# A change to a kernel

A Trainium2 kernel in Tile for eight cores. Each change is traced through the code before it is run; then its result is given, and at the end why.

## The reference

~~~python
import jax, jax.numpy as jnp
from jax import lax
import numpy as np
D_MODEL = 1024
BATCH = 1
SEQ = 512
DEPTH = 1
DEC_BATCH = 1
DEC_SEQ = 1024
PAST_LEN = 128
N_FOURIER_GROUPS = 4
FOURIER_GROUP_DIM = 128
FOURIER_WIDTH = N_FOURIER_GROUPS * FOURIER_GROUP_DIM
N_RET_HEADS = 8
RET_QK_DIM = 64
RET_V_DIM = 128
RET_QK_WIDTH = N_RET_HEADS * RET_QK_DIM
RET_V_WIDTH = N_RET_HEADS * RET_V_DIM
CHUNK = 128
ROPE_THETA = 10000.0
D_FF = 2816
CONV_WIDTH = 3
NORM_EPS = 1e-6
GN_EPS = 1e-5
IN_SPLITS = [FOURIER_WIDTH, RET_QK_WIDTH, RET_QK_WIDTH, RET_V_WIDTH, RET_V_WIDTH, D_MODEL, D_MODEL]
IN_WIDTH = sum(IN_SPLITS)
kernel_name = "hybrid_fnet_retention_convglu_encoder"
def rms_norm(x, g):
    xf = x.astype(jnp.float32)
    y = xf * lax.rsqrt(jnp.mean(xf * xf, axis=-1, keepdims=True) + NORM_EPS)
    return (y * g.astype(jnp.float32)).astype(x.dtype)
def rotary(x):
    s, d = x.shape[1], x.shape[-1]
    inv = ROPE_THETA ** (-jnp.arange(0, d, 2, dtype=jnp.float32) / d)
    ang = jnp.arange(s, dtype=jnp.float32)[:, None] * inv[None, :]
    cos = jnp.cos(ang)[None, :, None, :]
    sin = jnp.sin(ang)[None, :, None, :]
    xf = x.astype(jnp.float32)
    x1, x2 = xf[..., : d // 2], xf[..., d // 2:]
    return jnp.concatenate([x1 * cos - x2 * sin, x1 * sin + x2 * cos], axis=-1)
def fourier_mix(f):
    b, s, _ = f.shape
    fg = f.reshape(b, s, N_FOURIER_GROUPS, FOURIER_GROUP_DIM).astype(jnp.float32)
    y = jnp.fft.fft2(fg, axes=(1, 3), norm="ortho").real
    return y.reshape(b, s, FOURIER_WIDTH).astype(f.dtype)
def retention_direction(q, k, v, log_gamma, include_diag):
    b, s, h, dk = q.shape
    dv = v.shape[-1]
    n_chunks = s // CHUNK
    def chunks(t):
        return t.reshape(b, n_chunks, CHUNK, h, t.shape[-1]).transpose(1, 0, 3, 2, 4)
    qc, kc, vc = chunks(q), chunks(k), chunks(v)
    pos = jnp.arange(CHUNK, dtype=jnp.float32)
    diff = pos[:, None] - pos[None, :]
    mask = (diff >= 0) if include_diag else (diff > 0)
    inner_decay = jnp.where(mask[None], jnp.exp(log_gamma[:, None, None] * jnp.maximum(diff, 0.0)[None]), 0.0)
    q_decay = jnp.exp(log_gamma[:, None] * (pos + 1.0)[None])[..., None]
    k_decay = jnp.exp(log_gamma[:, None] * (CHUNK - 1.0 - pos)[None])[..., None]
    chunk_decay = jnp.exp(log_gamma * CHUNK)[:, None, None]
    def step(state, inp):
        qi, ki, vi = inp
        scores = jnp.einsum('bhqd,bhkd->bhqk', qi, ki) * inner_decay
        o = jnp.einsum('bhqk,bhke->bhqe', scores, vi) + jnp.einsum('bhqd,bhde->bhqe', qi * q_decay, state)
        state = chunk_decay * state + jnp.einsum('bhkd,bhke->bhde', ki * k_decay, vi)
        return state, o
    s0 = jnp.zeros((b, h, dk, dv), jnp.float32)
    _, o = lax.scan(step, s0, (qc, kc, vc))
    return o.transpose(1, 0, 3, 2, 4).reshape(b, s, h, dv)
def bidirectional_retention(q, k, v, g, decay_logit):
    b, s = q.shape[0], q.shape[1]
    log_gamma = jax.nn.log_sigmoid(decay_logit.astype(jnp.float32))
    qr = rotary(q) * (RET_QK_DIM ** -0.5)
    kr = rotary(k)
    vf = v.reshape(b, s, N_RET_HEADS, RET_V_DIM).astype(jnp.float32)
    o_fwd = retention_direction(qr, kr, vf, log_gamma[0], True)
    o_bwd = retention_direction(qr[:, ::-1], kr[:, ::-1], vf[:, ::-1], log_gamma[1], False)[:, ::-1]
    o = o_fwd + o_bwd
    mu = jnp.mean(o, axis=-1, keepdims=True)
    var = jnp.mean(jnp.square(o - mu), axis=-1, keepdims=True)
    o = (o - mu) * lax.rsqrt(var + GN_EPS)
    return o.reshape(b, s, RET_V_WIDTH).astype(v.dtype) * jax.nn.silu(g)
def encoder_layer(x, norm1_g, w_in, w_four_proj, w_ret_proj, w_out, ret_decay_logit,
                  norm2_g, w_up, conv_w, conv_b, w_down):
    b, s, _ = x.shape
    u = rms_norm(x, norm1_g)
    proj = u @ w_in
    f, q, k, v, g_ret, g_a, g_b = jnp.split(proj, list(np.cumsum(IN_SPLITS[:-1])), axis=-1)
    branch_a = fourier_mix(f) @ w_four_proj
    q = q.reshape(b, s, N_RET_HEADS, RET_QK_DIM)
    k = k.reshape(b, s, N_RET_HEADS, RET_QK_DIM)
    branch_b = bidirectional_retention(q, k, v, g_ret, ret_decay_logit) @ w_ret_proj
    merged = jax.nn.sigmoid(g_a) * branch_a + jax.nn.sigmoid(g_b) * branch_b
    x = x + merged @ w_out
    u2 = rms_norm(x, norm2_g)
    h_gate, h_val = jnp.split(u2 @ w_up, 2, axis=-1)
    hp = jnp.pad(h_gate, ((0, 0), (1, 1), (0, 0)))
    h_conv = hp[:, :-2] * conv_w[0] + hp[:, 1:-1] * conv_w[1] + hp[:, 2:] * conv_w[2] + conv_b
    x = x + (jax.nn.gelu(h_conv, approximate=False) * h_val) @ w_down
    return x
def setup_float32(seed: int = 0) -> dict:
    key = jax.random.key(0)
    ks = jax.random.split(key, 16)
    f32 = jnp.float32
    gamma0 = 1.0 - 2.0 ** (-5.0 - np.arange(N_RET_HEADS, dtype=np.float32))
    logit0 = jnp.asarray(np.log(gamma0 / (1.0 - gamma0)).astype(np.float32))
    decay_logit = logit0[None, None, :] + 0.05 * jax.random.normal(ks[7], (DEPTH, 2, N_RET_HEADS), f32)
    return {
        "x_prompt": jax.random.normal(ks[0], (BATCH, SEQ, D_MODEL), f32),
        "x_sample": jax.random.normal(ks[1], (DEC_BATCH, DEC_SEQ, D_MODEL), f32),
        "norm1_g": 1.0 + 0.02 * jax.random.normal(ks[2], (DEPTH, D_MODEL), f32),
        "w_in": jax.random.normal(ks[3], (DEPTH, D_MODEL, IN_WIDTH), f32) * D_MODEL ** -0.5,
        "w_four_proj": jax.random.normal(ks[4], (DEPTH, FOURIER_WIDTH, D_MODEL), f32) * FOURIER_WIDTH ** -0.5,
        "w_ret_proj": jax.random.normal(ks[5], (DEPTH, RET_V_WIDTH, D_MODEL), f32) * RET_V_WIDTH ** -0.5,
        "w_out": jax.random.normal(ks[6], (DEPTH, D_MODEL, D_MODEL), f32) * D_MODEL ** -0.5,
        "ret_decay_logit": decay_logit,
        "norm2_g": 1.0 + 0.02 * jax.random.normal(ks[8], (DEPTH, D_MODEL), f32),
        "w_up": jax.random.normal(ks[9], (DEPTH, D_MODEL, 2 * D_FF), f32) * D_MODEL ** -0.5,
        "conv_w": jax.random.normal(ks[10], (DEPTH, CONV_WIDTH, D_FF), f32) * CONV_WIDTH ** -0.5,
        "conv_b": 0.01 * jax.random.normal(ks[11], (DEPTH, D_FF), f32),
        "w_down": jax.random.normal(ks[12], (DEPTH, D_FF, D_MODEL), f32) * D_FF ** -0.5,
        "final_norm_g": 1.0 + 0.02 * jax.random.normal(ks[13], (D_MODEL,), f32),
    }
def reference_float32(x_prompt, x_sample, norm1_g, w_in, w_four_proj, w_ret_proj, w_out, ret_decay_logit,
              norm2_g, w_up, conv_w, conv_b, w_down, final_norm_g):
    def trunk(x):
        for l in range(DEPTH):
            x = encoder_layer(x, norm1_g[l], w_in[l], w_four_proj[l], w_ret_proj[l], w_out[l],
                              ret_decay_logit[l], norm2_g[l], w_up[l], conv_w[l], conv_b[l], w_down[l])
        return rms_norm(x, final_norm_g)
    y_prompt = trunk(x_prompt)
    y_sample = trunk(x_sample)
    return (y_prompt, y_sample)
_drawn_inputs = setup_float32
def setup_float32(seed=0):
    import zlib
    import numpy as np
    out = dict(_drawn_inputs(seed))
    spreads = {}
    factors = {'norm1_g': 3.409, 'norm2_g': 4.077, 'conv_b': 23.395, 'final_norm_g': 7.509}
    for name, (base, spread) in spreads.items():
        noise = np.random.default_rng([zlib.crc32(name.encode()), seed]).standard_normal(out[name].shape)
        drawn = base * np.exp(spread * noise) if base else spread * noise
        out[name] = __import__('jax').numpy.asarray(drawn.astype(out[name].dtype))
    for name, factor in factors.items():
        out[name] = (out[name] * factor).astype(out[name].dtype)
    return out
def setup_inputs():
    return {k: jnp.asarray(v).astype(jnp.bfloat16) for k, v in setup_float32(0).items()}
def reference(**inputs):
    out = reference_float32(**{k: v.astype(jnp.float32) for k, v in inputs.items()})
    return jax.tree.map(lambda v: v.astype(jnp.bfloat16), out)
~~~

## The kernel

This version passes the check below. Parts that the changes do not touch are left out, as marked.

~~~python
import math
import ml_dtypes
import numpy as np
import concourse.bass as bass
import concourse.tile as tile
from concourse import mybir
from concourse.libnrt import (
    PhysicalAddress,
    get_dma_mask_from_physical,
    logical_to_physical_core_id,
)
BF = mybir.dt.bfloat16
F32 = mybir.dt.float32
I32 = mybir.dt.int32
AF = mybir.ActivationFunctionType
OP = mybir.AluOpType
AX = mybir.AxisListType
NCOL = 1542
PB = 2
SB = 516
XN = 1584
XPB = 16
XSB = 544
def input_shard_spec():
    return {"ret_decay_logit": (None, None, ("core_a", "core_b", "hbm"))}
def _tables():
    t = {}
    inv = 10000.0 ** (-np.arange(0, 64, 2, dtype=np.float64) / 64)
    ang = np.arange(1024)[:, None] * inv[None, :]
    c, s = np.cos(ang), np.sin(ang)
    rope = np.concatenate([c, -s, s], axis=1)
    t["rope"] = rope.reshape(8, 128, 96).transpose(1, 0, 2).astype(ml_dtypes.bfloat16)
    a = 2 * np.pi * ((np.arange(256)[:, None] * np.arange(512)[None, :]) % 512) / 512
    tab = np.stack([np.cos(a), -np.sin(a)], 0).reshape(2, 2, 128, 512)
    t["fs"] = tab.transpose(2, 0, 1, 3).astype(ml_dtypes.bfloat16)
    p1 = 2 * np.pi * np.arange(512) / 1024
    p2 = 2 * np.pi * np.arange(256) / 512
    tw = np.concatenate(
        [np.cos(p1).reshape(4, 128), np.cos(p2).reshape(2, 128), np.sin(p1).reshape(4, 128), np.sin(p2).reshape(2, 128)], 0
    )
    t["tw"] = tw.T.astype(np.float32)
    a = 2 * np.pi * ((np.arange(128)[:, None] * np.arange(128)[None, :]) % 128) / 128
    cc, ss = np.cos(a) / math.sqrt(128), np.sin(a) / math.sqrt(128)
    t["ch"] = np.concatenate(
        [cc[:, 64:65], cc[:, 0:32], 0 * ss[:, 64:65], ss[:, 0:32], cc[:, 32:33], cc[:, 32:64], -ss[:, 32:33], ss[:, 32:64]], 1
    ).astype(ml_dtypes.bfloat16)
    j = np.arange(128)[:, None].astype(np.float64)
    i = np.arange(128)[None, :].astype(np.float64)
    eq = np.where(j < 64, i + 1, 128 - i)
    pos = np.concatenate([eq, np.maximum(i - j, 0), np.maximum(j - i, 0), 127 - j, j], 1)
    t["pos"] = pos.astype(ml_dtypes.bfloat16)
    t["pair4"] = (np.equal.outer(np.arange(128) % 32, np.arange(128) % 32) / 1024).astype(np.float32)
    t["pair"] = (np.equal.outer(np.arange(128) % 64, np.arange(128) % 64) / 1024).astype(np.float32)
    mk = np.zeros((128, 2, 2, 66))
    mk[np.arange(65), 0, 0, np.arange(1, 66)] = 1
    mk[127, 0, 1, 0] = 1
    mk[np.arange(63, 128), 1, 0, np.arange(65)] = 1
    mk[0, 1, 1, 65] = 1
    t["mk"] = mk.reshape(128, 264).astype(ml_dtypes.bfloat16)
    t["id"] = np.eye(128).astype(ml_dtypes.bfloat16)
    return t
def _a2a_masks(src_phys, dst_phys):
    taken = 0
    out = {}
    order = sorted(range(8), key=lambda r: bin(get_dma_mask_from_physical(src_phys, dst_phys[r])).count("1"))
    for r in order:
        free = get_dma_mask_from_physical(src_phys, dst_phys[r]) & ~taken
        es = [e for e in range(16) if free >> e & 1][:2]
        assert len(es) == 2
        m = sum(1 << e for e in es)
        taken |= m
        out[r] = m
    return out
def kernel(tc: tile.TileContext, ins: dict, outs: list) -> None:
    nc = tc.nc
    tabs = {k: nc.inline_tensor(v, name="tab_" + k) for k, v in _tables().items()}
    x_p, x_s = ins["x_prompt"], ins["x_sample"]
    w_in = ins["w_in"]
    with (
        tc.sbuf_pool(name="big", bufs=1) as big,
        tc.psum_pool(name="ps", bufs=1) as ps,
    ):
        A1, A2, BB, CC = 0, 49920, 49920 + 90112, 49920 + 90112 + 49152
        cnt = [0]
        def at(off, shape, dt, name):
            return big.tile(shape, dt, name=name, offset=off)
        class Bump:
            def __init__(self, off, end):
                self.off, self.end = off, end
            def __call__(self, shape, dt, name):
                n = int(np.prod(shape[1:])) * mybir.dt.size(dt)
                n = (n + 31) // 32 * 32
                t = at(self.off, shape, dt, name)
                self.off += n
                assert self.off <= self.end, (name, self.off, self.end)
                return t
        def mm():
            cnt[0] += 1
            return ps.tile([128, 512], F32, name=f"mm{cnt[0]}", tag="mm", bufs=8)
        def tr():
            return mm()[:].bitcast(BF).rearrange("p (a b) -> p a b", b=128)
        c = Bump(CC, CC + 23456)
        ident = c([128, 128], BF, "ident")
        ones = c([128, 128], BF, "ones")
        vecs = c([128, 113], F32, "vecs")
        xo = c([128, 8, 196], BF, "xo")
        uo = c([128, 8, 196], BF, "uo")
        sgr = c([128, 8, 196], BF, "sgr")
        ta = c([128, 8, 196], BF, "ta")
        tb = c([128, 8, 196], BF, "tb")
        yrecv = c([128, 4, 196], BF, "yrecv")
        rrecv = c([128, 8, 196], BF, "rrecv")
        small = c([128, 128], F32, "small")
        onesf = c([128, 128], F32, "onesf")
        mcol = c([128, 1], BF, "mcol")
        nhalf = c([128, 4], F32, "nhalf")
        nexp = c([128, 2], F32, "nexp")
        dg = c([128, 196], BF, "dg")
        lgb = c([128, 2], BF, "lgb")
        xT = at(A1, [128, 8, XN], BF, "xT")
        sq8 = [at(A1 + 25344 + 4096 * i, [128, 8, 256], BF, f"sq8_{i}") for i in range(3)]
        sq4 = [at(A1 + 37632 + 3072 * i, [128, 4, 256], BF, f"sq4_{i}") for i in range(2)]
        sq2 = [at(A1 + 39680 + 3072 * i, [128, 2, 256], BF, f"sq2_{i}") for i in range(2)]
        sqsum = at(A1 + 43776, [128, XN], BF, "sqsum")
        a = Bump(A2, A2 + 90112)
        o_raw = a.off
        a.off += 2048
        wqk = a([128, 8, 128], BF, "wqk")
        wv = a([128, 8, 128], BF, "wv")
        qq = at(o_raw, [128, 12, 128], BF, "qq")
        zk = at(o_raw + 3072, [128, 12, 64], BF, "zk")
        o_t = a.off
        wfT = a([128, 8, 128], BF, "wfT")
        vrows = a([128, 128], BF, "vrows")
        vrows1 = a([128, 128], BF, "vrows1")
        chn = a([128, 66], BF, "chn")
        mk = a([128, 132], BF, "mk")
        kf0 = a([128, 12, 128], BF, "kf0")
        kb0 = a([128, 12, 128], BF, "kb0")
        wall = a([128, 8, 322], BF, "wall")
        fsT = a([128, 2, 2, 512], BF, "fsT")
        lhsC = a([128, 6, 128], BF, "lhsC")
        lhsS = a([128, 6, 128], BF, "lhsS")
        lc2 = a([128, 6, 128], BF, "lc2")
        ls2 = a([128, 6, 128], BF, "ls2")
        ftm = a([128, 3, 4, 66], BF, "ftm")
        rope = a([128, 8, 96], BF, "rope")
        rtmp = [a([128, 4, 128], BF, f"rtmp{i}") for i in range(4)]
        pos = a([128, 386], BF, "pos")
        tw = a([128, 12], F32, "tw")
        rob = a([128, 196], BF, "rob")
        dtm = a([128, 128], F32, "dtm")
        qdec = a([128, 128], BF, "qdec")
        dmat = a([128, 128], BF, "dmat")
        proj = a([128, 12, 322], BF, "proj")
        qkT = a([128, 3, 8, 128], BF, "qkT")
        qfbT = a([128, 12, 128], BF, "qfbT")
        sT = a([128, 12, 128], BF, "sT")
        S = a([128, 12, 128], F32, "S")
        Sb = a([128, 12, 128], BF, "Sb")
        o_osq = a.off
        osq = [a([128, 4, 128], BF, f"osq{i}") for i in range(2)]
        rtok = [a([128, 4, 128], BF, f"rtok{i}") for i in range(2)]
        ybuf = a([64, NCOL], BF, "ybuf")
        o_rbuf = a.off
        rbuf = a([128, NCOL], BF, "rbuf")
        wg = [at(BB + 8192 * i, [128, 8, 512], BF, f"wg{i}") for i in range(6)]
        wfour = at(A1 + 25344, [128, 4, 1024], BF, "wfour")
        wret = at(A1 + 25344 + 8192, [128, 8, 1024], BF, "wret")
        wout = at(A1, [128, 8, 1024], BF, "wout")
        sc = nc.scalar
        sy = nc.sync
        ve = nc.vector
        gp = nc.gpsimd
        pe = nc.tensor
        wz = at(o_osq, [128, 512], BF, "wz")
        ve.memset(ones[:], 1.0)
        ve.memset(wz[:], 0.0)
        gp.dma_start(out=ident[:], in_=tabs["id"][:, :])
        gp.dma_start(out=vrows1[0:8, :], in_=ins["norm1_g"][0].rearrange("(k p) -> k p", p=128))
        gp.dma_start(out=lgb[:], in_=ins["ret_decay_logit"][0].rearrange("a b -> b a").to_broadcast([128, 2]))
        sy.dma_start_transpose(out=xT[:, :, XSB : XSB + 128], in_=x_s[0, 0:128, :])
        gp.memset(nexp[:], math.e)
        gp.memset(S[:, 0, :], 0.0)
        gp.memset(S[:, 8, :], 0.0)
        for lo, hi in ((0, 2), (514, 516), (1540, 1542)):
            gp.memset(ybuf[:, lo:hi], 0.0)
            gp.memset(rbuf[:, lo:hi], 0.0)
        for lo, hi in ((XPB - 2, XPB), (XPB + 512, XPB + 514), (XSB - 2, XSB), (XSB + 1024, XSB + 1026)):
            gp.memset(xT[:, :, lo:hi], 0.0)
        w_k = w_in[0].rearrange("(k p) n -> p k n", p=128)
        gp.memset(mcol[:], 1.0 / 1024)
        gp.memset(nhalf[:], -0.5)
        gp.memset(onesf[:], 1.0)
        ve.memset(vrows[:], 0.0)
        xoff = [XSB + 128 * i for i in range(8)] + [XPB + 128 * i for i in range(4)]
        def xload(i, n=2):
            src = x_s[0, 128 * i : 128 * (i + n), :] if i < 8 else x_p[0, 128 * (i - 8) : 128 * (i - 8 + n), :]
            sy.dma_start_transpose(out=xT[:, :, xoff[i] : xoff[i] + 128 * n], in_=src)
        pa_ = sc.partition_id()
        sc.dma_start(out=wqk[:, :, 0:64], in_=w_k[:, :, bass.ds(pa_ * 64 + 512, 64)])
        sc.dma_start(out=wqk[:, :, 64:128], in_=w_k[:, :, bass.ds(pa_ * 64 + 1024, 64)])
        sc.dma_start(out=wv[:], in_=w_k[:, :, bass.ds(pa_ * 128 + 1536, 128)])
        ps_ = sy.partition_id()
        sy.dma_start(out=chn[:], in_=tabs["ch"][:, bass.ds((ps_ % 2) * 66, 66)])
        xload(1, 1)
        sy.dma_start_transpose(
            out=wfT[:].rearrange("p k d -> p (k d)").unsqueeze(1), in_=w_in[0][:, bass.ds((ps_ // 2) * 128, 128)]
        )
        pid = ve.partition_id()
        xload(2, 1)
        xload(3, 1)
        sy.dma_start(out=pos[:], in_=tabs["pos"][:, :])
        xload(4)
        xload(6)
        sy.dma_start(out=rope[:], in_=tabs["rope"][:, :, :])
        xload(8)
        xload(10)
        sy.dma_start(out=tw[:], in_=tabs["tw"][:, :])
        sy.dma_start(out=mk[:], in_=tabs["mk"][:, bass.ds((ps_ % 2) * 132, 132)])
        def load_wg(i, eng=sy):
            c0 = 2560 + (512 * i + 1024) % 3072
            eng.dma_start(out=wg[i][:], in_=w_k[:, :, c0 : c0 + 512])
        load_wg(0)
        sy.dma_start(out=fsT[:], in_=tabs["fs"][:, :, :, :])
        load_wg(1)
        sy.dma_start(out=vrows[8:16, :], in_=ins["norm2_g"][0].rearrange("(k p) -> k p", p=128))
        sy.dma_start(out=vrows[16:82, :], in_=ins["conv_w"][0].flatten().rearrange("(k p) -> k p", p=128))
        sy.dma_start(out=vrows[82:104, :], in_=ins["conv_b"][0].rearrange("(k p) -> k p", p=128))
        load_wg(2)
        def load_k(w, nm, eng=sy, k0=0, k1=8):
            src = ins[nm][0].rearrange("(k p) n -> p k n", p=128)
            for k in range(k0, k1, 2):
                eng.dma_start(out=w[:, k : k + 2, :], in_=src[:, k : k + 2, :])
        def load_late():
            for i in (3, 4, 5):
                load_wg(i)
            src = ins["w_four_proj"][0].rearrange("(g c) n -> c g n", c=128)
            for p0, r0, n in ((0, 64, 1), (1, 0, 32), (33, 97, 31), (64, 96, 1), (65, 32, 32), (97, 65, 31)):
                sy.dma_start(out=wfour[p0 : p0 + n, :, :], in_=src[r0 : r0 + n, :, :])
            load_k(wret, "w_ret_proj", k1=2)
        def rsq(y, v, eps, eng=ve):
            n = y.shape[-1]
            eng.tensor_scalar(out=y, in0=v, scalar1=eps, scalar2=None, op0=OP.add)
            gp.tensor_tensor(out=y, in0=y, in1=nhalf[0 : y.shape[0], 0:n], op=OP.pow)
        g1 = vecs[:, 104:112]
        g2 = vecs[:, 8:16]
        lgx = small[:, 0:2]
        lab = small[:, 2:4]
        labs = small[:, 12:14]
        lg = small[:, 4:6]
        lgq = small[:, 6:7]
        kd = small[:, 7:9]
        g128 = small[:, 9:10]
        ln8 = vecs[:, 112:113]
        ve.memset(ln8, -math.log(8.0))
        def decay():
            ve.scalar_tensor_tensor(out=labs, in0=lgb[:], scalar=-1.0, in1=lgb[:], op0=OP.mult, op1=OP.min)
            ve.tensor_scalar(out=lgx, in0=lgb[:], scalar1=0.0, scalar2=None, op0=OP.min)
            gp.tensor_tensor(out=lab, in0=nexp[:], in1=labs, op=OP.pow)
            sc.activation(out=lab, in_=lab, func=AF.Ln, bias=1.0)
        def decay_b():
            gp.tensor_tensor(out=lg, in0=lgx, in1=lab, op=OP.subtract)
            gp.tensor_copy(out=lgq[0:64], in_=lg[0:64, 0:1])
            gp.tensor_copy(out=lgq[64:128], in_=lg[64:128, 1:2])
        def decay_tables():
            sc.activation(out=g128, in_=lgq, func=AF.Exp, scale=128.0)
            sc.activation(out=qdec[:], in_=pos[:, 0:128], func=AF.Exp, scale=lgq, bias=ln8)
            ve.tensor_scalar(out=dtm[:], in0=pos[:, 128:256], scalar1=lg[:, 0:1], scalar2=None, op0=OP.mult)
            ve.scalar_tensor_tensor(
                out=dtm[:], in0=pos[:, 256:384], scalar=lg[:, 1:2], in1=dtm[:], op0=OP.mult, op1=OP.add
            )
            sc.activation(out=dmat[:], in_=dtm[:], func=AF.Exp, bias=ln8)
            sc.activation(out=kd[:, 0:1], in_=pos[:, 384:385], func=AF.Exp, scale=lg[:, 0:1])
            sc.activation(out=kd[:, 1:2], in_=pos[:, 385:386], func=AF.Exp, scale=lg[:, 1:2])
        wps = mm()
        def warm(n):
            for _ in range(n):
                pe.matmul(wps[:], lhsT=ones[:], rhs=wz[:], start=True, stop=True)
        vmean = small[:, 16:24]
        wsc = at(o_osq + 1024, [128, 128], BF, "wsc")
        def wall_prep():
            vp = tr()
            pe.transpose(vp[:, 0, 0:8], vrows1[0:8, :], ident[0:8, 0:8])
            ve.tensor_copy(out=g1, in_=vp[:, 0, 0:8])
            gp.tensor_tensor(
                out=wall[:, 4:6, 66:194], in0=wqk[:, 4:6, :], in1=g1[:, 4:6].unsqueeze(2).to_broadcast([128, 2, 128]), op=OP.mult
            )
            for k in range(4):
                ve.tensor_scalar(out=wall[:, k, 66:194], in0=wqk[:, k, :], scalar1=g1[:, k : k + 1], scalar2=None, op0=OP.mult)
            for k in range(6, 8):
                sc.activation(out=wall[:, k, 66:194], in_=wqk[:, k, :], func=AF.Copy, scale=g1[:, k : k + 1])
        def wall_v():
            for k in range(5, 8):
                sc.activation(out=wsc[:], in_=wv[:, k, :], func=AF.Copy, accum_out=vmean[:, k : k + 1])
            ve.tensor_reduce(out=vmean[:, 0:5], in_=wv[:, 0:5, :], axis=AX.X, op=OP.add)
            ve.scalar_tensor_tensor(out=vmean, in0=vmean, scalar=-1.0 / 128, in1=g1, op0=OP.mult, op1=OP.mult)
            for k in range(6):
                (gp if k == 5 else ve).tensor_scalar(
                    out=wall[:, k, 194:322], in0=wv[:, k, :], scalar1=g1[:, k : k + 1], scalar2=vmean[:, k : k + 1],
                    op0=OP.mult, op1=OP.add,
                )
            for k in range(6, 8):
                sc.activation(
                    out=wall[:, k, 194:322], in_=wv[:, k, :], func=AF.Identity, scale=g1[:, k : k + 1], bias=vmean[:, k : k + 1]
                )
        def wall_f():
            wms = []
            for half in range(2):
                wm = mm()
                for k in range(4):
                    pe.matmul(wm[:, 66 * k : 66 * (k + 1)], lhsT=wfT[:, 4 * half + k, :], rhs=chn[:], start=True, stop=True)
                wms.append(wm)
            for half in range(2):
                ve.tensor_tensor(
                    out=wall[:, 4 * half : 4 * half + 4, 0:66],
                    in0=wms[half][:, 0:264].rearrange("p (k n) -> p k n", k=4),
                    in1=g1[:, 4 * half : 4 * half + 4].unsqueeze(2).to_broadcast([128, 4, 66]),
                    op=OP.mult,
                )
        def vecs_prep():
            vp = tr()
            pe.transpose(vp[:, 0, :], vrows[:], ident[:])
            ve.tensor_copy(out=vecs[:, 0:104], in_=vp[:, 0, 0:104])
        rs_s = small[:, 24:34]
        rs_p = small[:, 34:40]
        rcol = [25 + t for t in range(8)] + [35 + t for t in range(4)]
        scr = iter(range(48, 120, 4))
        coff = [SB + 128 * i for i in range(8)] + [PB + 128 * i for i in range(4)]
        def sqa(j, eng):
            o = xoff[2 * j]
            xs = xT[:, :, o : o + 256]
            if eng is sc:
                sc.activation(out=sq8[j % 3][:], in_=xs, func=AF.Square)
            else:
                eng.tensor_tensor(out=sq8[j % 3][:], in0=xs, in1=xs, op=OP.mult)
        def sqh(*js):
            for j in js:
                ve.tensor_tensor(out=sq4[j % 2][:], in0=sq8[j % 3][:, 0:4, :], in1=sq8[j % 3][:, 4:8, :], op=OP.add)
            for j in js:
                ve.tensor_tensor(out=sq2[j % 2][:], in0=sq4[j % 2][:, 0:2, :], in1=sq4[j % 2][:, 2:4, :], op=OP.add)
            for j in js:
                o = xoff[2 * j]
                ve.tensor_tensor(out=sqsum[:, o : o + 256], in0=sq2[j % 2][:, 0, :], in1=sq2[j % 2][:, 1, :], op=OP.add)
        def rst_mm(lo):
            q = mm()
            for t in range(lo, lo + 4):
                pe.matmul(q[:, t - lo : t - lo + 1], lhsT=sqsum[:, xoff[t] : xoff[t] + 128], rhs=mcol[:], start=True, stop=True)
            y = small[:, rcol[lo] : rcol[lo] + 4]
            ve.tensor_scalar(out=y, in0=q[:, 0:4], scalar1=1e-6, scalar2=None, op0=OP.add)
        def rst_pow(lo):
            y = small[:, rcol[lo] : rcol[lo] + 4]
            gp.tensor_tensor(out=y, in0=y, in1=nhalf[:], op=OP.pow)
        def rst(lo):
            rst_mm(lo)
            rst_pow(lo)
        pps = {}
        def pmm(t, ks=range(8), c0=0, c1=322):
            if t not in pps:
                pps[t] = mm()
            p = pps[t]
            for k in ks:
                pe.matmul(
                    p[:, c0:c1], lhsT=xT[:, k, xoff[t] : xoff[t] + 128], rhs=wall[:, k, c0:c1], start=k == 0, stop=k == 7
                )
        def pev(t):
            sc.activation(out=proj[:, t, :], in_=pps[t][:, 0:322], func=AF.Copy, scale=small[:, rcol[t] : rcol[t] + 1])
        rcnt = [0]
        def ropes(t0, c0):
            a_, b_ = rtmp[2 * (rcnt[0] % 2)], rtmp[2 * (rcnt[0] % 2) + 1]
            rcnt[0] += 1
            src = proj[:, t0 : t0 + 4, 66:194].rearrange("p t (b d) -> p t b d", b=4)
            b4 = b_[:].rearrange("p t (b d) -> p t b d", b=4)
            def half(h):
                return lambda: ve.tensor_tensor(
                    out=b4[:, :, h::2, :], in0=src[:, :, 1 - h :: 2, :],
                    in1=rope[:, c0 : c0 + 4, 32 + 32 * h : 64 + 32 * h].unsqueeze(2).to_broadcast([128, 4, 2, 32]), op=OP.mult,
                )
            def add(o, lo, en):
                return lambda: en.tensor_tensor(out=o, in0=a_[:, :, lo : lo + 64], in1=b_[:, :, lo : lo + 64], op=OP.add)
            return [
                lambda: ve.tensor_tensor(
                    out=a_[:].rearrange("p t (b d) -> p t b d", b=4), in0=src,
                    in1=rope[:, c0 : c0 + 4, 0:32].unsqueeze(2).to_broadcast([128, 4, 4, 32]), op=OP.mult,
                ),
                half(0),
                half(1),
                add(zk[:, t0 : t0 + 4, :], 64, ve),
                add(qq[:, t0 : t0 + 4, 0:64], 0, ve),
                add(qq[:, t0 : t0 + 4, 64:128], 0, gp),
            ]
        def run(fs):
            for f_ in fs:
                f_()
        def kfb(t0, en, which=None):
            for d in (0, 1) if which is None else (which,):
                o = (kf0, kb0)[d][:, t0 : t0 + 4, 64 * d : 64 * d + 64]
                en.tensor_scalar(out=o, in0=zk[:, t0 : t0 + 4, :], scalar1=kd[:, d : d + 1], scalar2=None, op0=OP.mult)
        def ret_tp(t0):
            p = tr()
            for i in range(4):
                pe.transpose(p[:, i, :], qq[:, t0 + i, :], ident[:])
            for i in range(2):
                pe.transpose(p[:, 4 + i, :], zk[:, t0 + 2 * i : t0 + 2 * i + 2, :].rearrange("p a b -> p (a b)"), ident[:])
            g = t0 // 4
            sc.activation(out=qkT[:, g, 0:6, :], in_=p[:, 0:6, :], func=AF.Copy)
        def ret_qfb(t0):
            ve.tensor_tensor(
                out=qfbT[:, t0 : t0 + 4, :], in0=qkT[:, t0 // 4, 0:4, :],
                in1=qdec[:].unsqueeze(1).to_broadcast([128, 4, 128]), op=OP.mult,
            )
        def ret_sc(t0):
            g = t0 // 4
            ss = [mm(), mm()]
            for i in range(4):
                h = slice(64 * (i % 2), 64 * (i % 2) + 64)
                pe.matmul(
                    ss[i % 2][:, 128 * (i // 2) : 128 * (i // 2 + 1)],
                    lhsT=qkT[h, g, 4 + i // 2, :], rhs=qkT[h, g, i, :], start=True, stop=True,
# ... lines 420 to 426 left out
        def ret_kv(t0, n):
            kvs = kv_ps[t0] = []
            for g in range(n // 4):
                p = mm()
                for i in range(4):
                    t, u = t0 + 4 * g + i, t0 + n - 1 - (4 * g + i)
                    if 4 * g + i == n - 1:
                        break
                    sl = p[:, 128 * i : 128 * (i + 1)]
                    pe.matmul(sl[0:64], lhsT=kf0[:, t, 0:64], rhs=proj[:, t, 194:322], start=True, stop=True)
                    pe.matmul(sl[64:128], lhsT=kb0[:, u, 64:128], rhs=proj[:, u, 194:322], start=True, stop=True)
                kvs.append(p)
        def ret_state(t0, i):
            ve.scalar_tensor_tensor(
                out=S[:, t0 + i + 1, :], in0=S[:, t0 + i, :], scalar=g128,
                in1=kv_ps[t0][i // 4][:, 128 * (i % 4) : 128 * (i % 4 + 1)], op0=OP.mult, op1=OP.add,
            )
        def ret_sb(t0, n):
            ve.tensor_copy(out=Sb[0:64, t0 : t0 + n, :], in_=S[0:64, t0 : t0 + n, :])
            sc.activation(out=Sb[64:128, t0 : t0 + n, :], in_=S[64:128, t0 : t0 + n, :][:, ::-1, :], func=AF.Copy)
# ... lines 447 to 462 left out
        def ret_back(t0, u):
            p = tr()
            for i in range(4):
                pe.transpose(p[:, i, :], rtok[u][:, i, :], ident[:])
            sc.activation(
                out=rbuf[:, coff[t0] : coff[t0] + 512], in_=p[:, 0:4, :].rearrange("p t n -> p (t n)"), func=AF.Copy, scale=0.5
            )
        def fourier_pre(t0, n, l0, en):
# ... lines 471 to 476 left out
            def part(ap, c0):
                return ap[:, :, c0 + 2 : c0 + 33][:, :, ::-1]
            fs = []
            E = lambda **kw: fs.append(lambda: en.tensor_tensor(**kw))
# ... lines 481 to 484 left out
            E(out=o, in0=f0, in1=f1, op=OP.subtract)
            E(out=m1, in0=o, in1=tw[:, l0 : l0 + h].unsqueeze(2).to_broadcast([128, h, 66]), op=OP.mult)
            E(out=m2, in0=o, in1=tw[:, 6 + l0 : 6 + l0 + h].unsqueeze(2).to_broadcast([128, h, 66]), op=OP.mult)
            E(out=lc[:, :, 64:97], in0=m1[:, :, 0:33], in1=m2[:, :, 33:66], op=OP.subtract)
            E(out=lc[:, :, 97:128], in0=part(m1, 0), in1=part(m2, 33), op=OP.add)
# ... lines 490 to 495 left out
        def fourier_mm(n, l0, s0):
# ... lines 497 to 499 left out
            N = 32 * n
# ... lines 501 to 515 left out
        def tok_rstd(sq, y):
            q = mm()
            n = len(sq)
            for e, (lo, hi) in enumerate(((0, 128), (128, 196))):
                for k in range(n):
                    pe.matmul(q[0 : hi - lo, e : e + 1], lhsT=sq[k][:, lo:hi], rhs=mcol[:], start=k == 0, stop=k == n - 1)
            ve.tensor_scalar(out=y[:, 0:1], in0=q[:, 0:1], scalar1=1e-6, scalar2=None, op0=OP.add)
            ve.tensor_scalar(out=y[0:68, 1:2], in0=q[0:68, 1:2], scalar1=1e-6, scalar2=None, op0=OP.add)
            gp.tensor_tensor(out=y, in0=y, in1=nhalf[:, 0:2], op=OP.pow)
        def bcast(y, diag):
            ve.tensor_scalar(out=diag[:, 0:128], in0=ident[:], scalar1=y[:, 0:1], scalar2=None, op0=OP.mult)
            ve.tensor_scalar(out=diag[0:68, 128:196], in0=ident[0:68, 0:68], scalar1=y[0:68, 1:2], scalar2=None, op0=OP.mult)
            q = mm()
            pe.matmul(q[:, 0:128], lhsT=ones[:], rhs=diag[:, 0:128], start=True, stop=True)
            pe.matmul(q[:, 128:196], lhsT=ones[0:68, :], rhs=diag[0:68, 128:196], start=True, stop=True)
            return q
        WS, WP = slice(66, 196), slice(0, 66)
        own = small[:, 120:125]
        def own_xo_s():
            ve.tensor_copy(out=xo[:, :, WS], in_=xT[:, :, bass.ds(pid * 128 + XSB - 1, 130)])
            gp.tensor_tensor(out=uo[:, :, WS], in0=xo[:, :, WS], in1=g1.unsqueeze(2).to_broadcast([128, 8, 130]), op=OP.mult)
        def own_xo_p():
            ve.tensor_copy(out=xo[:, :, WP], in_=xT[:, :, bass.ds(pid * 64 + XPB - 1, 66)])
            gp.tensor_tensor(out=uo[:, :, WP], in0=xo[:, :, WP], in1=g1.unsqueeze(2).to_broadcast([128, 8, 66]), op=OP.mult)
        def own_bc(w):
            q = mm()
            pe.matmul(q[:, 0 : w.stop - w.start], lhsT=ones[:], rhs=dg[:, w], start=True, stop=True)
            sc.activation(out=rob[:, w], in_=q[:, 0 : w.stop - w.start], func=AF.Copy)
        def own_dg_s():
            ve.tensor_copy(out=own[:, 0:3], in_=rs_s[:, bass.ds(pid, 3)])
            for lo, hi, i, e in ((67, 195, 1, slice(0, 128)), (66, 67, 0, slice(127, 128)), (195, 196, 2, slice(0, 1))):
                ve.tensor_scalar(out=dg[:, lo:hi], in0=ident[:, e], scalar1=own[:, i : i + 1], scalar2=None, op0=OP.mult)
        def own_dg_p():
            ve.tensor_copy(out=own[:, 3:4], in_=rs_p[:, bass.ds(pid // 2 + 1, 1)])
            ve.tensor_copy(out=own[:, 4:5], in_=rs_p[:, bass.ds(pid // 2 + (pid % 2) * 2, 1)])
            ve.tensor_scalar(out=dg[:, WP], in0=mk[:, 0:66], scalar1=own[:, 3:4], scalar2=None, op0=OP.mult)
            ve.scalar_tensor_tensor(out=dg[:, WP], in0=mk[:, 66:132], scalar=own[:, 4:5], in1=dg[:, WP], op0=OP.mult, op1=OP.add)
        def own_uo(w):
            n = w.stop - w.start
            ve.tensor_tensor(out=uo[:, :, w], in0=uo[:, :, w], in1=rob[:, w].unsqueeze(1).to_broadcast([128, 8, n]), op=OP.mult)
        gps = {}
        def gate_mm(m, w, es=(0, 1)):
            p = gps.setdefault(m, None) or mm()
            gps[m] = p
            for e in es:
                mt = m + e
                for k in range(8):
                    pe.matmul(
                        p[:, 196 * e + w.start : 196 * e + w.stop],
                        lhsT=wg[mt // 4][:, k, 128 * (mt % 4) : 128 * (mt % 4 + 1)],
                        rhs=uo[:, k, w], start=k == 0, stop=k == 7,
                    )
        def gate(m, w=slice(0, 196), es=(0, 1)):
            gate_mm(m, w, es)
            p = gps[m]
            dst_t = (ta, tb, sgr)[m // 8]
            j = m % 8
            p3 = p[:, 0:392].rearrange("p (e n) -> p e n", e=2)
            sc.activation(out=dst_t[:, j : j + 2, :], in_=p3, func=AF.Tanh, scale=0.5)
            if m >= 16:
                ve.scalar_tensor_tensor(
                    out=sgr[:, j : j + 2, :], in0=sgr[:, j : j + 2, :], scalar=1.0, in1=p3, op0=OP.add, op1=OP.mult
                )
        ET = mybir.EngineType
# ... lines 580 to 702 left out
                        def dst(ap):
                            return bass.Dst(ap, rid=pa.rid, pnc=pa.pnc, write_sem=cc.sems[0].sem)
# ... lines 705 to 720 left out
        with tc.manual_schedule(engines={ET.SP}):
            wu = []
            wu_k = ins["w_up"][0].rearrange("(k p) n -> p k n", p=128)
            for i in range(11):
# ... lines 725 to 727 left out
                for t, c0 in ((g, 256 * i), (v, 2816 + 256 * i)):
                    for k in (0, 4):
                        sy.dma_start(out=t[:, k : k + 4, :], in_=wu_k[:, k : k + 4, c0 : c0 + 256])
                wu.append((g, v))
        for m in range(14, 24, 2):
# ... lines 733 to 748 left out
        NB = (512, 256, 256, 256, 256)
# ... lines 750 to 769 left out
        for i in range(11):
            sy.dma_start(out=wd[i][:], in_=wd_k[:, 2 * i : 2 * i + 2, :])
        fg = ins["final_norm_g"].rearrange("(h n) -> h n", h=2)
        for h in range(2):
            sy.dma_start(out=fing[64 * h : 64 * h + 64, :], in_=fg[h : h + 1, :].to_broadcast([64, 512]))
        sy.dma_start(out=pair[:], in_=tabs["pair"][:, :])
        sy.dma_start(out=pair4[:], in_=tabs["pair4"][:, :])
        fg = ins["final_norm_g"].rearrange("(h n) -> h n", h=4)
        for h in range(4):
            sy.dma_start(out=fing4[32 * h : 32 * h + 32, :], in_=fg[h : h + 1, :].to_broadcast([32, 256]))
        outb = [b([128, n], BF, f"outb{i}") for i, n in enumerate(NB)]
        zb = [b([128, 512], F32, f"zb{i}") for i in range(2)]
# ... lines 782 to 787 left out
        def up_mm(i):
            g, v = wu[i // 2]
            cs = slice(128 * (i % 2), 128 * (i % 2) + 128)
            p = mm()
            for k in range(8):
                pe.matmul(p[:, 0:196], lhsT=g[:, k, cs], rhs=uo[:, k, :], start=k == 0, stop=k == 7)
            for k in range(8):
                pe.matmul(p[:, 196:390], lhsT=v[:, k, cs], rhs=uo[:, k, 1:195], start=k == 0, stop=k == 7)
            return p[:, 0:196], p[:, 196:390]
        def up_post(i, pg, pv):
            hg, hc, ge = hgs[i % 3], hcs[i % 3], ges[i % 3]
            def cw(j):
                return vecs[:, 16 + 22 * j + i : 17 + 22 * j + i]
            ve.tensor_tensor(out=hg[:], in0=pg, in1=r2b[:], op=OP.mult)
            sc.activation(out=hc[:], in_=hg[:, 1:195], func=AF.Identity, scale=cw(1), bias=vecs[:, 82 + i : 83 + i])
            ve.scalar_tensor_tensor(out=hc[:], in0=hg[:, 0:194], scalar=cw(0), in1=hc[:], op0=OP.mult, op1=OP.add)
            ve.scalar_tensor_tensor(out=hc[:], in0=hg[:, 2:196], scalar=cw(2), in1=hc[:], op0=OP.mult, op1=OP.add)
            sc.activation(out=ge[:], in_=hc[:], func=AF.Gelu)
            gp.tensor_tensor(out=ge[:], in0=ge[:], in1=r2b[:, 1:195], op=OP.mult)
            ve.tensor_tensor(out=hT[:, i, :], in0=ge[:], in1=pv, op=OP.mult)
# ... lines 808 to 828 left out
        def down_mm(bi, ks):
            T, G, h0, _, _ = blocks[bi]
            N = 1024 // G
# ... lines 832 to 848 left out
        def down_post(bi):
            T, G, h0, oi, row = blocks[bi]
            N = 1024 // G
# ... lines 852 to 891 left out
            if G == 2:
                sy.dma_start(out=outs[oi][0].rearrange("(a p) c -> p a c", p=128), in_=rv[:])
            else:
                ov = outs[oi][0].rearrange("(a r t) c -> a r t c", a=2, r=4)
                for a_ in range(2):
                    sy.dma_start(out=ov[a_, :, row : row + T, :], in_=rv[:, a_, :])
        with tc.collective(replica_groups=[list(range(8))], shared_outs=[rv[:] for rv in recv], sems=6) as gc:
            ko = range(22)
# ... lines 900 to 909 left out
~~~

## The check

Each version is built for the chip and then run in the instruction-level simulator with its race detector on. The run must end, and the outputs must be finite and agree with the reference within bounds. A version can fail by a data race, a semaphore race, a deadlock, NaN or inf, wrong values, a read of memory that it has not written, or a refusal by the build. The simulator fills memory that was never written with NaN and refuses most reads of bytes that still belong to an earlier tile. Tile gives a tile its slot at its first write; tiles of one tag take their slots in the order in which the code first writes them, while other ready work may be reordered; a deadlock over slots is found when the kernel is built.

## Change 1, to the kernel above

~~~diff
--- before.py
+++ after.py
@@ -38,7 +38,7 @@
     tw = np.concatenate(
         [np.cos(p1).reshape(4, 128), np.cos(p2).reshape(2, 128), np.sin(p1).reshape(4, 128), np.sin(p2).reshape(2, 128)], 0
     )
-    t["tw"] = tw.T.astype(np.float32)
+    t["tw"] = np.ascontiguousarray(tw.T).astype(np.float32)
     a = 2 * np.pi * ((np.arange(128)[:, None] * np.arange(128)[None, :]) % 128) / 128
     cc, ss = np.cos(a) / math.sqrt(128), np.sin(a) / math.sqrt(128)
     t["ch"] = np.concatenate(
@@ -48,7 +48,7 @@
     i = np.arange(128)[None, :].astype(np.float64)
     eq = np.where(j < 64, i + 1, 128 - i)
     pos = np.concatenate([eq, np.maximum(i - j, 0), np.maximum(j - i, 0), 127 - j, j], 1)
-    t["pos"] = pos.astype(ml_dtypes.bfloat16)
+    t["pos"] = np.concatenate([pos.astype(ml_dtypes.bfloat16).view(np.float32), t.pop("tw")], 1)
     t["pair4"] = (np.equal.outer(np.arange(128) % 32, np.arange(128) % 32) / 1024).astype(np.float32)
     t["pair"] = (np.equal.outer(np.arange(128) % 64, np.arange(128) % 64) / 1024).astype(np.float32)
     mk = np.zeros((128, 2, 2, 66))
@@ -146,8 +146,8 @@
         ftm = a([128, 3, 4, 66], BF, "ftm")
         rope = a([128, 8, 96], BF, "rope")
         rtmp = [a([128, 4, 128], BF, f"rtmp{i}") for i in range(4)]
-        pos = a([128, 386], BF, "pos")
-        tw = a([128, 12], F32, "tw")
+        ptw = a([128, 205], F32, "ptw")
+        pos, tw = ptw[:, 0:193].bitcast(BF), ptw[:, 193:205]
         rob = a([128, 196], BF, "rob")
         dtm = a([128, 128], F32, "dtm")
         qdec = a([128, 128], BF, "qdec")
@@ -210,13 +210,12 @@
         pid = ve.partition_id()
         xload(2, 1)
         xload(3, 1)
-        sy.dma_start(out=pos[:], in_=tabs["pos"][:, :])
+        sy.dma_start(out=ptw[:], in_=tabs["pos"][:, :])
         xload(4)
         xload(6)
         sy.dma_start(out=rope[:], in_=tabs["rope"][:, :, :])
         xload(8)
         xload(10)
-        sy.dma_start(out=tw[:], in_=tabs["tw"][:, :])
         sy.dma_start(out=mk[:], in_=tabs["mk"][:, bass.ds((ps_ % 2) * 132, 132)])
         def load_wg(i, eng=sy):
             c0 = 2560 + (512 * i + 1024) % 3072
~~~

### Trace

1. Hunks, in order.
 - `t["tw"]` gets `np.ascontiguousarray`; values and shape stay [128, 12] fp32.
 - `t["pos"]` becomes the bf16 table viewed as fp32, joined with `t.pop("tw")`; the key `tw` leaves the table dict.
 - SBUF: `pos` (BF, 386) and `tw` (F32, 12) become one tile `ptw` [128, 205] F32, with `pos` and `tw` as access patterns into it. Later Bump offsets move.
 - Load: one `sy.dma_start(out=ptw[:], ...)` in the place of the `pos` load.
 - The separate `tw` load is removed. No PSUM bank or hand-written semaphore is touched.

2. Host shapes. `pos` joins eq (128), i-j (128), j-i (128), 127-j (1) and j (1), so 386 columns. Each row is 386*2 = 772 bytes, and 772/4 = 193 fp32 words, with no remainder. The `tw` rows are 4+2+4+2 = 12, transposed to [128, 12]. The join is [128, 205], equal to `ptw`.

3. Can the `.view(np.float32)` fail? It needs a last axis that is contiguous. The 128-wide pieces come from broadcasting a [128,1] against a [1,128], which lays out row-major; `np.concatenate` and `astype` keep that. The view is legal. `ascontiguousarray` makes the other half row-major as well, so the joined table is row-major. Both halves are already float32, so the join copies bits.

4. Do the packed words survive the trip? Columns 2m and 2m+1 form word m, low half first. Where the odd column is 0 and the even one is not, the word is a subnormal; for example, max(i-j,0) or max(j-i,0) can give 0x00003F80. The largest bf16 value is 128 = 0x4300, so no word has an all-ones exponent and none is NaN or inf. The only instruction that handles the words as fp32 is the load, fp32 to fp32. The Trainium skill makes casting a SWDGE-only feature; no cast is present, so SP may issue this copy and nothing converts a value.

5. Dict lifetime: the right side evaluates `t.pop("tw")` after `t["tw"]` was set earlier in `_tables`. Then `tabs` has no `tw` key. The one printed user, `in_=tabs["tw"][:, :]`, is removed by the last hunk. `tabs["pos"][:, :]` is now [128, 205] fp32 and matches `ptw[:]`.

6. The views. `ptw[:, 0:193].bitcast(BF)` covers bytes 0 to 771 of a row: 386 bf16 elements, with a partition step of 205*2 = 410. `ptw[:, 193:205]` starts at byte 772 = 4*193, on a 4-byte boundary for fp32. A bitcast of an access pattern is already used in `mm()[:].bitcast(BF)`, there on a full tile; here the slice is narrower than the row, but the row step is a whole number of bf16 elements, so the view is expressible.

7. Are the readers legal on an access pattern instead of a tile? `pos[:, 0:128]`, `pos[:, 128:256]`, `pos[:, 256:384]`, `pos[:, 384:385]` and `pos[:, 385:386]` slice it again, as `g1[:, 4:6]` does with a slice of `vecs`. The last index reaches 385, inside 386. `tw[:, l0 : l0 + h].unsqueeze(2)` and `tw[:, 6 + l0 : 6 + l0 + h]` stay within 12: for h=4, l0=0 columns 0-3 and 6-9; for h=2, l0=4 columns 4-5 and 10-11. Operand dtypes are still bf16 and fp32. The bf16 column at 384 starts at byte 768 and the one at 385 at byte 770, both multiples of 2.

8. Who writes before the first read? The one load fills all 820 bytes of each partition. `decay_tables` reads `pos` and the printed `fourier_pre` lines read `tw`, all later in the trace; part of `fourier_pre` is left out and nothing is inferred from it. Both names refer to tile `ptw`, so Tile records a read-after-write on that DMA and makes the waits. The lost `tw` load takes its own automatic wait with it; the `tw` readers now depend on an earlier DMA on the same queue. No reader writes `pos` or `tw`, so sharing a tile adds no conflict.

9. Space: 772 rounds to 800 and 48 to 64, 864 in all; 820 rounds to 832. Region `a` shrinks by 32 bytes. `rob`, `dtm` and the rest move down 32, still multiples of 32. `wz` and `wsc` use `o_osq`, taken after the move, so the overlay moves too. `xT` and `wfT`, the printed transpose destinations, lie before the change and keep their alignment.

10. Weighing: no fault found. The riskiest access is the bf16 view of a partial row of an fp32 tile; `ptw[:, 0:193].bitcast(BF)` against the 193-word host view closes it, both halves being in the same byte order. The remaining doubt is the builder's handling of a bitcast on a slice. The forecast is that the version passes with the same values as before.

Verdict before the run: it passes the check (chance of passing: 92 in 100).

### Result

The version passed the check.

## Why change 1 passed

A near version produced NaN or inf:

~~~text
concourse.bass_interp.WorkerFailure: Worker process crashed during simulation: 1 (exit code 1), 2 (exit code 1), 3 (exit code 1), 4 (exit code 1), 5 (exit code 1), 6 (exit code 1), 7 (exit code 1), 8 (exit code 1)
Worker 1 raised bass_rust.NonfiniteError: tab_pos has 16 nan elements, 0.03048780487804878%
(The other workers' errors are in this exception's `raised`, and on stderr.)
~~~

From that version to this one:

~~~diff
--- before.py
+++ after.py
@@ -49,5 +49,5 @@
     eq = np.where(j < 64, i + 1, 128 - i)
     pos = np.concatenate([eq, np.maximum(i - j, 0), np.maximum(j - i, 0), 127 - j, j], 1)
-    t["pos"] = np.concatenate([pos.astype(ml_dtypes.bfloat16), t.pop("tw").view(ml_dtypes.bfloat16)], 1)
+    t["pos"] = np.concatenate([pos.astype(ml_dtypes.bfloat16).view(np.float32), t.pop("tw")], 1)
     t["pair4"] = (np.equal.outer(np.arange(128) % 32, np.arange(128) % 32) / 1024).astype(np.float32)
     t["pair"] = (np.equal.outer(np.arange(128) % 64, np.arange(128) % 64) / 1024).astype(np.float32)
@@ -147,6 +147,6 @@
         rope = a([128, 8, 96], BF, "rope")
         rtmp = [a([128, 4, 128], BF, f"rtmp{i}") for i in range(4)]
-        pos = a([128, 410], BF, "pos")
-        tw = pos[:, 386:410].bitcast(F32)
+        ptw = a([128, 205], F32, "ptw")
+        pos, tw = ptw[:, 0:193].bitcast(BF), ptw[:, 193:205]
         rob = a([128, 196], BF, "rob")
         dtm = a([128, 128], F32, "dtm")
@@ -211,5 +211,5 @@
         xload(2, 1)
         xload(3, 1)
-        sy.dma_start(out=pos[:], in_=tabs["pos"][:, :])
+        sy.dma_start(out=ptw[:], in_=tabs["pos"][:, :])
         xload(4)
         xload(6)
~~~

The risk is the dtype in which the load reads the packed table, because the simulator tests the values of each operand read in the dtype of the view through which it is read. The load reads `tabs["pos"][:, :]` with no bitcast, so here that is the declared dtype.

The near version declared it bf16: `t.pop("tw").view(ml_dtypes.bfloat16)` splits each fp32 twiddle into two halves. The low half is mantissa bits; where its bits 14 to 7 are all ones and its bits 6 to 0 are not all zero, it reads as a bf16 NaN. The message, `tab_pos has 16 nan elements, 0.03048780487804878%`, fits: 16 of 128 * 410 = 52480. The `pos` part is finite bf16, so the 16 must be low halves of `tw`.

Now `pos.astype(ml_dtypes.bfloat16).view(np.float32)` declares fp32. A word's sign and exponent come from its high bf16 half, so a finite bf16 there gives a finite word; `tw` stays true fp32. `ptw[:, 0:193].bitcast(BF)` restores the same 386 values, and `ptw[:, 193:205]` starts at byte 772, a multiple of 4.

The rule is that a table must be finite in the dtype of the view through which it is read; the message shows a case of it where that view has the declared dtype. The near load copied bf16 to bf16, so a chip would likely have received the right bytes (not run).

The trace in hindsight. Step 4 decided it: the load is the one use of the words as fp32, and no word has an all-ones exponent.

Step 4 has one false example: "max(i-j,0) or max(j-i,0) can give 0x00003F80". The first grows with i, so with an even column nonzero the next odd one is too; max(j-i,0) gives that word at odd j, i = j-1. The conclusion stands.

Step 7 takes h and l0 from lines that are left out. Step 8's "No reader writes" rests partly on such lines too. The pass settles step 10's doubt over a bitcast on a slice. The recounted sizes hold: 205 * 4 = 820, and 864 - 832 = 32.

To carry over. When a change packs tables of two dtypes into one constant, check that every word is finite in the dtype of each view through which it is read, which is the declared dtype where the read takes no bitcast: bf16 pairs seen as fp32 stay finite if the high halves are, while fp32 split into bf16 halves can show NaN.
